# A change to a kernel

A Trainium2 kernel in raw Bass. Each change is traced through the code before it is run; then its result is given, and at the end why.

## The inputs

From the reference program:

~~~python
D_MODEL = 1024
BATCH = 1
SEQ = 256
DEPTH = 1
MEM_LEN = 256
HEAD_DIM = 64
LRU_WIDTH = D_MODEL // 2
LRU_BLOCKS = 8
LRU_BLOCK_W = LRU_WIDTH // LRU_BLOCKS
CONV_W = 4
LRU_C = 8.0
MOBA_HEADS = 4
MOBA_WIDTH = MOBA_HEADS * HEAD_DIM
MOBA_BLOCK = 256
MOBA_TOPK = 3
Q_CHUNK = 128
MEM_HEADS = 4
MEM_WIDTH = MEM_HEADS * HEAD_DIM
MIX_WIDTH = LRU_WIDTH + MOBA_WIDTH + MEM_WIDTH
IN_WIDTH = 2 * LRU_WIDTH + 3 * MOBA_WIDTH + MEM_WIDTH
D_FF = ((8 * D_MODEL // 3 + 127) // 128) * 128
NORM_EPS = 1e-6
DEPTH_2 = 2
CONV_DIM = 512
CONV_WIDTH = 3
NSA_HEADS = 8
NSA_GROUPS = 2
HEADS_PER_GROUP = NSA_HEADS // NSA_GROUPS
ROT_DIM = HEAD_DIM // 4
ROPE_THETA = 500000.0
CMP_BLOCK = 32
CMP_STRIDE = 16
CMP_HIDDEN = 256
SLC_BLOCK = 64
N_SELECT = 16
WINDOW = 512
MEM_HEAD_DIM = 128
D_FF_2 = 2816
Q_BLOCK = 128
EPS = 1e-6
NEG = -1e30
BIG = 1e30
MIX_IN = 3 * CONV_DIM + NSA_HEADS * HEAD_DIM + 6 * NSA_GROUPS * HEAD_DIM + 3 * NSA_HEADS + MEM_HEADS * MEM_HEAD_DIM + 3 * D_MODEL
def setup_inputs(seed=0):
    out = dict(first_inputs(seed))
    for name, value in second_inputs(seed + 1).items():
        if name != "x":
            out[name + "_2"] = value
    return out
def setup_inputs(seed=0):
    import zlib
    import numpy as np
    out = dict(_drawn_inputs(seed))
    spreads = {}
    factors = {'ffn1_norm': 3.093,
     'mix_norm': 3.153,
     'mem_norm': 8.0,
     'lru_a_b': 55.08,
     'lru_x_b': 46.236,
     'moba_q_norm': 8.0,
     'moba_k_norm': 8.0,
     'mem_q_norm': 8.0,
     'mem_k_norm': 8.0,
     'ffn2_norm': 10.843,
     'mem_norm_2': 39.869,
     'cmp_pos_k_2': 64.0,
     'cmp_k_b1_2': 200.0,
     'cmp_v_b1_2': 200.0,
     'lru_conv_b': 4.967,
     'ffn1_norm_pre_2': 38.467,
     'ffn1_norm_post_2': 55.275,
     'mix_norm_post_2': 30.786,
     'cmp_pos_v_2': 8.0,
     'cmp_k_w1_2': 8.0,
     'cmp_k_w2_2': 8.0,
     'cmp_v_w1_2': 8.0,
     'cmp_v_w2_2': 8.0,
     'w_branch_nsa_2': 6.361,
     'ffn2_norm_pre_2': 44.349,
     'ffn2_norm_post_2': 64.0,
     'conv_w_2': 4.635,
     'w_branch_conv_2': 4.719}
    for name, (base, spread) in spreads.items():
        noise = np.random.default_rng([zlib.crc32(name.encode()), seed]).standard_normal(out[name].shape)
        drawn = base * np.exp(spread * noise) if base else spread * noise
        out[name] = __import__('jax').numpy.asarray(drawn.astype(out[name].dtype))
    for name, factor in factors.items():
        out[name] = (out[name] * factor).astype(out[name].dtype)
    return out
~~~

## The kernel

This version passes the check below. Parts that the changes do not touch are left out, as marked.

~~~python
from contextlib import ExitStack
import numpy as np
import concourse.bass as bass
from concourse import mybir
F32 = mybir.dt.float32
F32R = mybir.dt.float32r
I32 = mybir.dt.int32
ALU = mybir.AluOpType
ACT = mybir.ActivationFunctionType
AX_X = mybir.AxisListType.X
P = 128
T = 256
TT = T // P
D = 1024
KD = D // P
# ... lines 16 to 22 left out
HD = 64
MEM_HD = 128
# ... lines 25 to 28 left out
CMP_BLOCK, CMP_STRIDE = 32, 16
N_CMP = T // CMP_STRIDE - 1
CMP_HIDDEN = 256
CMP_PAIRS = CMP_BLOCK // 2
GROUPS = 2
NSA_HEADS = 8
GATES = 3 * NSA_HEADS
COLS = 32
# ... lines 37 to 39 left out
UNIT = 2048
# ... lines 41 to 52 left out
L_KV, L_Q, L_KVS, L_QMEM, L_STEPS = L_CONV + 6, L_CONV + 7, L_CONV + 9, L_CONV + 11, L_CONV + 13
L_MERGE = [L_STEPS + k for k in (0, 3, 6, 7)] + [L_STEPS + k for k in range(8, 16)]
# ... lines 55 to 63 left out
F_MEMK, F_MEMV, F_CONV, F_KV, F_GATE, F_Q, F_GATE_T, F_KVS, F_QMEM, F_PLAIN = 0, 2, 4, 10, 11, 12, 14, 15, (17, 20), 18
F_MERGE = [21, 24, 29, 32] + list(range(34, 42))
F_CMP, F_HID, F_ROT, F_KCVC, F_FILLS = (22, 27), (26, 31), (23, 25, 28, 30), 33, 42
assert F1_FILLS % 3 == 0 and F_FILLS % 3 == 0
S1_GATE, S1_SMALL = 0, 8
# ... lines 69 to 89 stand in the diff
    at = 0
    for name, width in widths:
        table[name] = (at, width)
        at += width
# ... lines 94 to 102 left out
class Section:
    def __init__(self, layer=None):
        self.layer = layer
    def at(self, first, per_layer, k):
        return k if self.layer is None else self.layer * per_layer + (first + k)
    def unit(self, n):
        return self.at(B1_UNITS, L_UNITS, n)
    def slot(self, n):
# ... lines 111 to 115 left out
    def fill(self, f):
        return self.at(F1_FILLS, F_FILLS, f)
def wait(eng, sem, value):
    if not isinstance(value, int) or value > 0:
        eng.wait_ge(sem, value)
# ... lines 121 to 124 left out
        self.sec, self.n = sec, 0
# ... lines 126 to 131 left out
    def link(self, ins):
        self.after(self.mark(ins))
# ... lines 134 to 137 left out
    def __init__(self, q, k, v, bias, scale, keys, causal, m, row, tile, first, last, factor=None):
        self.q, self.k, self.v, self.bias, self.scale = q, k, v, bias, scale
        self.keys, self.causal, self.m, self.row = keys, causal, m, row
        self.tile, self.first, self.last, self.factor = tile, first, last, factor
        self.key_tiles = -(-keys // P)
        self.tile_done = last and (m == P or row > 0)
    def width(self, i):
        return min(self.keys, P * (i + 1)) if self.causal else self.keys
    def rows(self, kt):
        return min(P, self.keys - P * kt)
    def span(self, kt):
        return P * kt if self.causal else 0
    def blocks(self):
        return [(kt, i, T * kt + P * i - self.span(kt))
                for kt in range(self.key_tiles) for i in range(TT) if P * i >= self.span(kt)]
    def pt_width(self):
        return T * self.key_tiles - sum(self.span(kt) for kt in range(self.key_tiles))
def build(nc, stream, b1_params, l_params, post_in, x_in, xT_in, mem1_in, mem1T_in, mem2_in, mem2T_in, pos_in, const_in, alibi_in, out):
    with ExitStack() as ctx:
# ... lines 157 to 162 left out
        def place(name, shape, start, dtype=F32):
            return nc.alloc_sbuf_tensor_at(name, shape, dtype, offset=start).ap()
        def new(name, shape, dtype=F32):
            return place(name, shape, room(4 * int(np.prod(shape[1:]))), dtype)
# ... lines 167 to 172 left out
        r_scaled = room(8192)
        xs = place("xs", [P, TT, D], r_scaled)
        heads1 = place("heads1", [P, TT, 16, HD], r_scaled)
        rot = place("rot", [P, TT, 16, HD], r_scaled)
# ... lines 177 to 197 left out
        conv_y = place("conv_y", [P, 4, T], r_big + 12288 + 4160)
        merge = place("merge", [P, 3 * KD * T], r_big)
# ... lines 200 to 207 left out
        br_hi = [place(f"br_hi{b}", [P, 4, T], r_mix + 8192 * (2 - b), F32R) for b in range(3)]
# ... lines 209 to 222 left out
        probT_odd = place("probT_odd", [P, 2, 512], r_qmem)
        v_sb = new("v_sb", [P, TT, 2, P])
        r_prob = room(4096)
        prob = place("prob", [P, 2, TT, T], r_prob)
# ... lines 227 to 229 left out
        br_t = place("br_t", [P, 2, 512], r_prob)
# ... lines 231 to 236 stand in the diff
        cmp_rows_at = plan["at"]
        cmp_rows = [new(f"cmp_rows{c}", [P, CMP_HIDDEN]) for c in range(2)]
# ... lines 239 to 245 stand in the diff
        trig = new("trig", [P, 2, TT, ROT])
        sums = new("sums", [P, 32])
        var = new("var", [P, 32])
        rstd = new("rstd", [P, 32])
        ysums = new("ysums", [P, 2 * TT])
        neg_half = new("neg_half", [P, 32])
        minus_one = new("minus_one", [P, LRU_TILES])
        norm_eps = new("norm_eps", [P, TT])
        half_rstd = new("half_rstd", [P, TT])
# ... lines 255 to 261 stand in the diff
        hid_u = [new(f"hid_u{c}", [P, 2, GROUPS * N_CMP]) for c in range(2)]
# ... lines 263 to 271 left out
        ident = cst("ident")
        causal = cst("causal")
        cmp_mask = cst("cmp_mask").rearrange("p (i n) -> p i n", i=TT)
        def psum(name):
            return ctx.enter_context(nc.psum_tensor(name, [P, 4, 512], F32))
        acc = psum("acc")
        work = psum("work")
# ... lines 279 to 293 left out
        zero_set, memx_ready = sem("zero_set"), sem("memx_ready")
# ... lines 295 to 302 left out
        small_ready, evac_done, row_first = sem("small_ready"), sem("evac_done"), sem("row_first")
        qk_ready, scored, exp_ready, p_ready = sem("qk_ready"), sem("scored"), sem("exp_ready"), sem("p_ready")
        pT_ready, pT_copied = sem("pT_ready"), sem("pT_copied")
        values_done, tile_hi, tile_lo = sem("values_done"), sem("tile_hi"), sem("tile_lo")
# ... lines 307 to 316 left out
        conv_ready, convhi_ready, convlo_ready = sem("conv_ready"), sem("convhi_ready"), sem("convlo_ready")
# ... lines 318 to 326 left out
        JOBS = (8, 28)
        PAIRS = (4, 14)
        TILES = (4, 8)
        PIECES = (2, NSA_HEADS + 1)
        def jobs_of(sec):
            if sec.layer is None:
# ... lines 333 to 341 left out
                for h in range(4):
                    made.append(Job(
                        q=lambda i, h=h: head(2, h)[:, P * i:P * i + P], k=lambda n, h=h: head(3, h)[:, 0:n],
                        v=lambda kt, h=h: memv[:, kt, T + HD * h:T + HD * h + HD],
                        bias=lambda i, n: cst("zero").to_broadcast([P, n]), scale=HD ** -0.5, keys=T,
# ... lines 347 to 349 left out
            for h in range(4):
                made.append(Job(
                    q=lambda i, h=h: qmemT[:, h, P * i:P * i + P], k=lambda n, h=h: memkT[:, h, 0:n],
                    v=lambda kt, h=h: memv[:, kt, MEM_HD * h:MEM_HD * h + MEM_HD],
                    bias=lambda i, n: cst("zero").to_broadcast([P, n]), scale=MEM_HD ** -0.5, keys=T, causal=False,
                    m=MEM_HD, row=0, tile=h, first=True, last=True))
            def nsa(h, s):
                g, pair, row = h // (NSA_HEADS // GROUPS), h // 2, HD * (h % 2)
                rows = slice(row, row + HD)
                common = dict(scale=HD ** -0.5, m=HD, row=row, tile=4 + pair)
                if s < 2:
                    return Job(
                        q=lambda i: headT[rows, pair, P * i:P * i + P],
                        k=lambda n: headT[rows, 4 + 2 * s + g, 0:n],
                        v=lambda kt: v_sb[:, kt, s, HD * g:HD * g + HD],
                        bias=lambda i, n: causal[:, P * i:P * i + n], keys=T, causal=True,
                        first=s == 0, last=False,
                        factor=lambda i: gates[:, i, 3 * h + 1 + s:3 * h + 2 + s], **common)
# ... lines 368 to 374 stand in the diff
                for s in range(3):
                    made += [nsa(2 * t, s), nsa(2 * t + 1, s)]
# ... lines 377 to 386 stand in the diff
            return acc[:, 3, T * (t % 2):T * (t % 2) + T]
        def head_bank(name):
            return acc[:, EARLY_HEADS.index(name), :] if name in EARLY_HEADS else work[:, F1_MEMQ % 3, :]
# ... lines 390 to 516 left out
        def _(act):
# ... lines 518 to 523 left out
            def high_piece(sec, n, begin, end):
                s = sec.slot(n)
                if begin == 0:
                    act.wait_ge(unit_used, sec.unit(n - RING + 1))
                    act.wait_ge(landed[s], sec.landed(n))
                nc.scalar.activation(hi[:, s, begin:end], raw[:, s, begin:end], ACT.Copy).then_inc(hi_ready if end == UNIT else hi_piece, 1)
# ... lines 530 to 583 left out
            def ffn(sec, u0, k, begin=None, mem_gain=None, more=True, middle=None):
# ... lines 585 to 645 left out
                nc.scalar.activation(hT_last[0].rearrange("p f t -> p (f t)"), h_sb, ACT.Copy).then_inc(hThi_ready, 1)
# ... lines 647 to 651 left out
            def post_sums(sec, r, n, i, cs=range(2)):
                for c in cs:
                    sums_ready(act, sec, r, n, i, c)
                    nc.scalar.activation(xs[:, i, cols(c)], acc[:, 2 * i + c, :], ACT.Square,
                                         accum_out=ysums[:, 2 * i + c:2 * i + c + 1]).then_inc(ysq_ready, 1)
# ... lines 657 to 667 left out
            def copy_out(bank, dst, func=ACT.Copy):
                nc.scalar.activation(dst, bank, func).then_inc(evac_done, 1)
            def pair(tile, w):
                return tile[:, 2 * w:2 * w + 2, :].rearrange("p c t -> p (c t)")
# ... lines 672 to 685 stand in the diff
                    nc.scalar.activation(tile_dst(sec, job.tile)[0], tile_bank(sec, job.tile), ACT.Copy).then_inc(tile_hi, 1)
            sec = Section()
            act.dma_start(params[:, 0:KD * 3], b1_params[:, 0:KD * 3]).then_inc(gains_loaded, 16)
            act.dma_start(ident, const_in[:, 0:P]).then_inc(ident_loaded, 16)
# ... lines 690 to 707 left out
            def mem_squares(sec):
                act.wait_ge(mem_loaded, sec.at(32, 32, 32))
                for i in range(TT):
                    nc.scalar.activation(xs[:, i, :], mem_in[:, i, :], ACT.Square, accum_out=sums[:, i:i + 1]).then_inc(sq_ready, 1)
# ... lines 712 to 722 left out
            nc.scalar.activation(lam_t[:, 1, :], lam_t[:, 0, :], ACT.Exp).then_inc(lam_exp, 1)
            for w in range(2):
                bank = by_unit(sec, F1_LRU_X + w, B1_LRU_X + w)
                nc.scalar.activation(lru_in[:, 2 * w:2 * w + 2, CONV_W - 1:], bank.rearrange("p (c t) -> p c t", c=2),
                                     ACT.Copy).then_inc(evac_done, 1)
# ... lines 728 to 802 left out
            for layer in range(LAYERS):
# ... lines 804 to 835 left out
                ins.then_inc(evac_done, 1)
# ... lines 837 to 842 left out
                nc.scalar.activation(gates.rearrange("p i n -> p (i n)"), bank[:, 0:TT * GATES], ACT.Sigmoid).then_inc(evac_done, 1)
                split_high(sec, L_KVS + 2)
                act.wait_ge(evac_done, sec.fill(F_Q + TT))
# ... lines 846 to 848 left out
                for i in range(TT):
                    bank = by_rows(sec, F_KVS, L_KVS + 1, i, 2).rearrange("p (s kv g d) -> p s kv g d", s=2, kv=2, g=GROUPS)
# ... lines 851 to 853 left out
                    nc.scalar.activation(v_sb[:, i, :, :].rearrange("p s (g d) -> p s g d", g=GROUPS),
                                         bank[:, :, 1, :, :], ACT.Copy).then_inc(evac_done, 1)
# ... lines 856 to 862 left out
                def merge_out(w):
                    copy_out(by_unit(sec, F_MERGE[w], L_MERGE[w]), merge[:, 512 * w:512 * w + 512])
                def step_work(kind, k):
                    if kind == "merge":
                        if k == 2:
                            merge_out(k)
                        split_high(sec, L_MERGE[k] + 2)
                        if k == 0:
                            for h in range(2):
# ... lines 872 to 878 stand in the diff
                        copy_out(by_unit(sec, F_CMP[k], L_CMP[k] + 1)[:, 0:CMP_HIDDEN], cmp_rows[k])
                    elif kind == "hid":
                        bank = by_small(sec, F_HID[k], S_HID[k])
                        for t in range(2):
                            ins = nc.scalar.activation(hid_x[k][:, t, :], bank[:, GROUPS * N_CMP * t:GROUPS * N_CMP * (t + 1)],
                                                       ACT.Identity, bias=lp(("k_b1", "v_b1")[k])[:, t:t + 1])
                        ins.then_inc(evac_done, 1)
                    elif kind == "rot":
                        copy_out(by_small(sec, F_ROT[k], S_ROT[k]), pair(headT, k))
# ... lines 888 to 895 stand in the diff
                def sigmoid(b):
                    g = merge[:, KD * T * b:KD * T * (b + 1)]
# ... lines 898 to 928 stand in the diff
                sigmoid(BRANCHES[2])
                for w in range(3, 6):
                    split_high(sec, L_BR + w + 2)
                for c in range(4):
                    act.wait_ge(merged_ready, layer * 4 + c + 1)
                    nc.scalar.activation(pair(merged_hi, c), pair(merged, c), ACT.Copy).then_inc(mhi_ready, 1)
# ... lines 935 to 954 left out
        def _(dve):
# ... lines 956 to 964 left out
            def low_piece(sec, n, begin, end, count):
                s = sec.slot(n)
                if end == UNIT:
                    dve.wait_ge(hi_ready, sec.unit(n + 1))
                else:
                    dve.wait_ge(hi_piece, sec.at(*PIECES, count))
                ins = nc.vector.tensor_tensor(lo[:, s, begin:end], raw[:, s, begin:end], hi[:, s, begin:end].bitcast(F32), ALU.subtract)
                if end == UNIT:
                    ins.then_inc(lo_ready, 1)
# ... lines 974 to 1123 left out
            def post_residual(sec, r, p, scale, i, eps, between=None):
# ... lines 1125 to 1136 left out
                for c in range(2):
                    step.after(scaled[c])
# ... lines 1139 to 1170 stand in the diff
                first_split_low(r)
# ... lines 1172 to 1191 left out
            def head_roots(first, n, scratch=squares):
                for i in range(TT):
                    part, square = heads1[:, i, first:first + n, :], scratch[:, i, 0:n, :]
# ... lines 1195 to 1209 left out
            for half in range(2):
                split_low(sec, B1_LRU_X + half + 3)
                dve.wait_ge(evac_done, F1_LRU_X + half + 1)
# ... lines 1213 to 1321 left out
            for layer in range(LAYERS):
# ... lines 1323 to 1351 left out
                dve.wait_ge(evac_done, sec.fill(F_KV))
# ... lines 1353 to 1370 left out
                dve.wait_ge(evac_done, sec.fill(F_GATE_T + 1))
# ... lines 1372 to 1386 left out
                def step_work(kind, k):
                    if kind == "merge":
# ... lines 1389 to 1397 stand in the diff
                    step.link(nc.vector.tensor_scalar(hid_u[k], hid_u[k], GELU_CUBE, 1.0, ALU.mult, ALU.add))
                    nc.vector.tensor_tensor(hid_u[k], hid_u[k], hid_x[k], ALU.mult).then_inc(cube_ready, 1)
                def hid_gated(k):
                    dve.wait_ge(tanh_ready, layer * 2 + k + 1)
# ... lines 1402 to 1408 stand in the diff
                    elif p == 1:
# ... lines 1410 to 1432 stand in the diff
                    dve.wait_ge(mhi_ready, layer * 4 + c + 1)
                    c2 = slice(2 * c, 2 * c + 2)
                    nc.vector.tensor_tensor(merged_lo[:, c2, :], merged[:, c2, :], merged_hi[:, c2, :].bitcast(F32),
                                            ALU.subtract).then_inc(mlo_ready, 1)
                for w in range(6):
# ... lines 1438 to 1445 stand in the diff
                    dve.wait_ge(gate_ready, layer * 3 + b + 1)
                    for k in range(2):
# ... lines 1448 to 1452 left out
                        bank = br_bank(w, k).rearrange("p (c t) -> p c t", c=2)
                        g = gate[:, BRANCHES[b], c, :]
                        if b == 0:
                            nc.vector.tensor_tensor(merged[:, c, :], bank, g, ALU.mult).then_inc(br_read, 1)
                            continue
                        t = br_t[:, k, :].rearrange("p (c t) -> p c t", c=2)
                        nc.vector.tensor_tensor(t, bank, g, ALU.mult).then_inc(br_read, 1)
# ... lines 1460 to 1484 left out
        def _(pe):
# ... lines 1486 to 1512 left out
            def rows(sec, n, f, a=(xT_hi, xT_lo)):
                for half in range(2):
                    rows_unit(sec, n, f, half, a)
# ... lines 1516 to 1598 left out
            def channels(sec, n, f, trip=0, a=(xT_hi, xT_lo), begin=0, end=2 * KD):
                if begin == 0:
                    bank_free(sec, f, trip)
                    parts_ready(sec, n, trip)
                last = channel_steps(sec, work[:, f % 3, :], n, a, begin, end)
                if end == 2 * KD:
                    last.then_inc(unit_used, 1)
# ... lines 1606 to 1711 left out
            def output(sec, n, a, ready, following, first=0):
# ... lines 1713 to 1721 left out
                for i in range(TT):
                    for c in range(2):
# ... lines 1724 to 1729 left out
                        elif i == 1:
# ... lines 1731 to 1743 stand in the diff
                for n in pair_of(p):
# ... lines 1745 to 1758 stand in the diff
                pe.wait_ge(pT_copied, sec.at(*JOBS, b + 1))
                banks = 2 if sec.layer is None else 1
                if jobs[a].first and jobs[a].tile >= banks:
                    pe.wait_ge(tile_lo, sec.at(*TILES, jobs[a].tile + 1 - banks))
                tiles = range(jobs[a].key_tiles)
                order = [(n, kt) for n in (a, b) for kt in tiles] if jobs[a].m == P else [(n, kt) for kt in tiles for n in (a, b)]
# ... lines 1765 to 1770 stand in the diff
                nc.tensor.matmul(work[:, 0, 0:P], norm_row[:, 0:P], norm_row[:, 0:P], start=True, stop=True)
# ... lines 1772 to 1790 left out
            def head_turn(name):
                kind = HEADS[name]
# ... lines 1793 to 1809 left out
            for p in range(len(jobs) // 2):
# ... lines 1811 to 1817 left out
                if p + 1 < len(jobs) // 2:
                    if p + 1 == 2:
                        pe.wait_ge(evac_done, F1_MEMQ + 1)
# ... lines 1821 to 1833 left out
            for layer in range(LAYERS):
# ... lines 1835 to 1888 left out
                def compressed_out():
                    k_w2, v_w2 = (lp(name).rearrange("p (t d) -> p t d", t=2) for name in ("k_w2", "v_w2"))
                    pe.wait_ge(evac_done, sec.fill(F_HID[1] + 1))
                    assert F_HID[1] >= F_KCVC - 3
                    pe.wait_ge(hid_ready, layer * 2 + 2)
                    for t in range(2):
                        nc.tensor.matmul(work[:, F_KCVC % 3, 0:GROUPS * N_CMP], k_w2[:, t, :], hid[0][:, t, :],
                                         start=t == 0, stop=t == 1)
                    for g in range(GROUPS):
                        for t in range(2):
                            last = nc.tensor.matmul(work[0:N_CMP, F_KCVC % 3, T + HD * g:T + HD * g + HD],
                                                    hid[1][:, t, N_CMP * g:N_CMP * g + N_CMP], v_w2[:, t, :],
                                                    start=t == 0, stop=t == 1)
                    last.then_inc(small_ready, 1)
                def step_work(kind, k):
                    if kind == "merge":
                        channels(sec, L_MERGE[k], F_MERGE[k])
                    elif kind == "cmp":
                        compressed(k)
                    elif kind == "hid":
                        hidden(k)
                    elif kind == "rot":
                        pe.wait_ge(rot_ready, layer + 1)
                        if k % 2:
                            bank_free(sec, F_HID[k // 2])
                        transposes(sec, F_ROT[k], lambda c, i: rot[:, i, 4 * k + 2 * c:4 * k + 2 * c + 2, :].rearrange("p h d -> p (h d)"))
# ... lines 1915 to 1937 stand in the diff
                        pe.wait_ge(br_read, layer * 12 + (2 * w - 2))
                    parts_ready(sec, n)
# ... lines 1940 to 1948 left out
                    last.then_inc(unit_used, 1)
# ... lines 1950 to 1956 stand in the diff
                pe.wait_ge(tile_lo, sec.at(*TILES, TILES[1]))
# ... lines 1958 to 1971 left out
def turn_parts():
    rest, parts = TURN, []
    for bits in (5, 14, 23):
        part = np.floor(rest * 2.0 ** bits) / 2.0 ** bits
# ... lines 1976 to 2002 left out
def output_units(w, first=0):
# ... lines 2004 to 2014 left out
        at, n = table[name]
# ... lines 2016 to 2022 left out
        at = 64 * (n % 2)
# ... lines 2024 to 2029 left out
        at, n = CONST[name]
# ... lines 2031 to 2099 left out
    ins = [nc.dram_tensor(name, a.shape, mybir.dt.from_np(a.dtype), kind="ExternalInput").ap() for name, a in arrays.items()]
# ... lines 2101 to 2104 left out
~~~

## The check

Each version is built for the chip and then run in the instruction-level simulator with its race detector on. The run must end, and the outputs must be finite and agree with the reference within bounds. A version can fail by a data race, a semaphore race, a deadlock, NaN or inf, wrong values, a read of memory that it has not written, or a refusal by the build. The simulator fills memory that was never written with NaN and refuses most reads of bytes that still belong to an earlier tile. The race detector takes semaphore waits and drains, with what follows from them, as order. Queue order serves between TensorE's matmuls and transposes, except in the row-tile case below; on another engine it does not order a compute instruction's write after an earlier compute instruction's read, whatever the distance. It also counts as data races, when nothing orders them, two engines on one PSUM bank and 32-partition quadrant, reads included; two matmuls from different row tiles of one tiling mode into one bank and quadrant; and two Pool instructions in which different Q7 cores both read or both write the same 16 partitions, the cores being counted from each operand's start partition. A wait on an engine's compute instruction covers its earlier compute instructions. Most reads of SBUF or PSUM bytes last written under another tensor's name are refused, padding included.

## Change 1, to the kernel above

~~~diff
--- before.py
+++ after.py
@@ -69,21 +69,18 @@
 S1_HEADS = {"q": 4, "k": 5, "mem_k": 6, "mem_q": 7}
 S_GATE, S_GATE_T, S_PLAIN, S_ROT, S_HID, S_KCVC, S_SMALL = 0, 1, 2, (4, 5, 7, 8), (6, 9), 10, 11
 STEP_WORK = {0: (("cmp", 0), ("rot", 0), ("merge", 1), ("rot", 1), ("hid", 0)),
-             1: (("cmp", 1), ("rot", 2), ("merge", 2), ("rot", 3), ("hid", 1), ("merge", 3)),
-             3: (("kcvc", 0),)}
-GELU_STEPS = {1: 0, 2: 1}
+             1: (("cmp", 1), ("rot", 2), ("merge", 2), ("rot", 3), ("hid", 1), ("merge", 3))}
 GELU_CUBE, GELU_SCALE = 0.044715, float(np.sqrt(2.0 / np.pi))
 HEADS = {"q": 0, "k": 1, "mem_q": 2, "mem_k": 3}
 EARLY_HEADS = ("q", "k", "mem_k")
-FIRST_NSA = 2
-CONV_STEP = 3
 CONV_FREE = 8
-def merge_parts(p):
-    if p < FIRST_NSA:
-        return ()
-    t, b = divmod(p - FIRST_NSA, 3)
-    first = 4 + 2 * t
-    return (((first, 0, 11),), ((first, 11, 2 * KD), (first + 1, 0, 6)), ((first + 1, 6, 2 * KD),))[b]
+MERGE3_CUT = 9
+NSA_PLAN = {0: (13, 18, 23), 1: (13, 23, 23), 2: (13, 23, 23), 3: (13, 23, 23)}
+def merge_pieces(t, begin, end):
+    for half in range(2):
+        a, b = max(begin - 2 * KD * half, 0), min(end - 2 * KD * half, 2 * KD)
+        if a < b:
+            yield 4 + 2 * t + half, a, b
 BRANCHES = (0, 2, 1)
 B1P, LP = {}, {}
 def columns(table, widths):
@@ -231,6 +228,8 @@
         r_pT = room(4096)
         squares = place("squares", [P, TT, 16, HD], r_prob)
         probT = place("probT", [P, 2, 512], r_pT)
+        prob_far = place("prob_far", [P, 2, TT, T], r_scaled)
+        probT_far = place("probT_far", [P, 2, 512], r_scaled + 4096)
         q_sb = place("q_sb", [P, TT, 512], r_pT)
         hT_last = [place(f"hT_last_{part}", [P, 2, T], r_pT + 2048 * n, F32R) for n, part in enumerate(("hi", "lo"))]
         const = new("const", [P, CONST_N])
@@ -239,7 +238,7 @@
         gate_rows = place("gate_rows", [P, T], cmp_rows_at)
         hid = [new(f"hid{c}", [P, 2, GROUPS * N_CMP]) for c in range(2)]
         kcT = new("kcT", [P, GROUPS * N_CMP])
-        vc = new("vc", [P, GROUPS, HD])
+        vc = new("vc", [P, GROUPS, 2, HD])
         gates = new("gates", [P, TT, GATES])
         pos_i = new("pos_i", [P, TT], I32)
         angle = new("angle", [P, 6, TT * ROT])
@@ -255,7 +254,7 @@
         norm_row = new("norm_row", [P, T])
         row_scale = new("row_scale", [P, TT])
         mem_row = new("mem_row", [P, T])
-        soft = new("soft", [P, 2, 3, TT])
+        soft = new("soft", [P, 6, 3, TT])
         passed = new("passed", [P, LAYERS * len(L_EXACT)])
         lam_t = new("lam_t", [P, 7, LRU_TILES])
         hid_x = [new(f"hid_x{c}", [P, 2, GROUPS * N_CMP]) for c in range(2)]
@@ -368,7 +367,7 @@
                 return Job(
                     q=lambda i: qT[rows, pair, P * i:P * i + P],
                     k=lambda n: kcT[rows, N_CMP * g:N_CMP * g + n],
-                    v=lambda kt: vc[0:N_CMP, g, :], bias=lambda i, n: cmp_mask[:, i, 0:n], keys=N_CMP,
+                    v=lambda kt: vc[:, g, :, :].rearrange("p h d -> p (h d)"), bias=lambda i, n: cmp_mask[:, i, 0:n], keys=N_CMP,
                     causal=False, first=False, last=True,
                     factor=lambda i: gates[:, i, 3 * h:3 * h + 1], **common)
             for t in range(NSA_HEADS // 2):
@@ -377,10 +376,29 @@
             return made
         def pair_of(p):
             return (2 * p, 2 * p + 1)
-        def score_bank(n):
-            return work[:, 3, :] if n % 4 == 3 else acc[:, n % 4, :]
+        def nsa_slot(sec, n):
+            return None if sec.layer is None or n < 4 else (n - 4) % 6
+        def prob_of(sec, n, i):
+            slot = nsa_slot(sec, n)
+            if slot is None:
+                return prob[:, n % 2, i, :]
+            if slot >= 4:
+                return prob[:, i, 0, P + COLS * (slot - 4):P + COLS * (slot - 4) + N_CMP]
+            return (prob, prob_far)[slot // 2][:, slot % 2, i, :]
+        def soft_of(sec, n, k):
+            slot = nsa_slot(sec, n)
+            return soft[:, n % 2 if slot is None else slot, k, :]
+        def score_bank(k):
+            return work[:, 3, :] if k % 4 == 3 else acc[:, k % 4, :]
+        def score_of(sec, n, i, w):
+            slot = nsa_slot(sec, n)
+            if slot is None:
+                return score_bank(n)[:, T * i:T * i + w]
+            if slot >= 4:
+                return score_bank(slot - 2)[:, P + COLS * i:P + COLS * i + w]
+            return score_bank(slot)[:, T * i:T * i + w]
         def probs(sec, n):
-            return probT_odd if sec.layer is None and n // 2 % 2 else probT
+            return (probT, probT_odd if sec.layer is None else probT_far)[n // 2 % 2]
         def tile_bank(sec, t):
             if sec.layer is None:
                 return (acc[:, 3, 0:T], work[:, 0, 0:T])[t % 2]
@@ -672,14 +690,21 @@
             def exps(sec, n, job):
                 for i in range(TT):
                     act.wait_ge(scored, sec.at(2 * JOBS[0], 2 * JOBS[1], 2 * n + i + 1))
-                    p = prob[:, n % 2, i, 0:job.width(i)]
-                    nc.scalar.activation(p, p, ACT.Exp, bias=soft[:, n % 2, 0, i:i + 1], scale=-1.0,
-                                         accum_out=soft[:, n % 2, 1, i:i + 1]).then_inc(exp_ready, 1)
+                    p = prob_of(sec, n, i)[:, 0:job.width(i)]
+                    nc.scalar.activation(p, p, ACT.Exp, bias=soft_of(sec, n, 0)[:, i:i + 1], scale=-1.0,
+                                         accum_out=soft_of(sec, n, 1)[:, i:i + 1]).then_inc(exp_ready, 1)
             def copy_pT(sec, n, job):
                 act.wait_ge(pT_ready, sec.at(*JOBS, n + 1))
-                wait(act, values_done, n // 2 - 1 if sec.layer is None else sec.at(*PAIRS, n // 2))
+                if sec.layer is None:
+                    wait(act, values_done, n // 2 - 1)
                 r, w = job.rows(0), job.pt_width()
                 nc.scalar.activation(probs(sec, n)[0:r, n % 2, 0:w], score_bank(n)[0:r, 0:w], ACT.Copy).then_inc(pT_copied, 1)
+            def copy_nsa(sec, t, slot, w):
+                turned = slot + 1 if slot < 2 else 2 * slot
+                act.wait_ge(pT_ready, sec.at(*JOBS, 4 + 6 * t + turned))
+                act.wait_ge(values_done, sec.at(*PAIRS, 2 + 3 * t))
+                nc.scalar.activation((probT, probT_far)[slot // 2][:, slot % 2, 0:w], score_bank(slot)[:, 0:w],
+                                     ACT.Copy).then_inc(pT_copied, 1 if slot < 2 else 2)
             def high_tile(sec, n, job):
                 if job.tile_done:
                     act.wait_ge(values_done, sec.at(*PAIRS, n // 2 + 1))
@@ -872,7 +897,7 @@
                                 high_piece(sec, L_MERGE[1], UNIT // 2 * h, UNIT // 2 * (h + 1))
                         elif k == 1:
                             split_high(sec, L_CMP[k] + 2)
-                        if k != 2:
+                        if k < 2:
                             merge_out(k)
                     elif kind == "cmp":
                         split_high(sec, L_CMP[k] + 3)
@@ -888,8 +913,11 @@
                     else:
                         bank = by_small(sec, F_KCVC, S_KCVC)
                         nc.scalar.activation(kcT, bank[:, 0:GROUPS * N_CMP], ACT.Copy, scale=0.5)
-                        nc.scalar.activation(vc[0:N_CMP, :, :].rearrange("p g d -> p (g d)"), bank[0:N_CMP, T:T + GROUPS * HD],
-                                             ACT.Copy, scale=0.5).then_inc(evac_done, 1)
+                        for h in range(2):
+                            ins = nc.scalar.activation(vc[COLS * h:COLS * h + N_CMP, :, h, :],
+                                                       bank[0:N_CMP, T:T + GROUPS * HD].rearrange("p (g d) -> p g d", g=GROUPS),
+                                                       ACT.Copy, scale=0.5)
+                        ins.then_inc(evac_done, 1)
                 def hid_tanh(k):
                     act.wait_ge(cube_ready, layer * 2 + k + 1)
                     nc.scalar.activation(hid_u[k], hid_u[k], ACT.Tanh, scale=GELU_SCALE).then_inc(tanh_ready, 1)
@@ -898,31 +926,54 @@
                     nc.scalar.activation(g, g, ACT.Sigmoid).then_inc(gate_ready, 1)
                 jobs = jobs_of(sec)
                 step_work("merge", 0)
-                for p in range(len(jobs) // 2):
+                for p in range(2):
                     for n in pair_of(p):
                         exps(sec, n, jobs[n])
-                    if p in GELU_STEPS:
-                        hid_tanh(GELU_STEPS[p])
+                    if p == 1:
+                        hid_tanh(0)
                     for kind, k in STEP_WORK.get(p, ()):
                         step_work(kind, k)
-                    for w, begin, end in merge_parts(p):
-                        high_piece(sec, L_MERGE[w] + 2, P * begin, P * end)
-                        if end == 2 * KD:
-                            if w == CONV_FREE:
-                                act.wait_ge(convlo_ready, layer + 1)
-                            merge_out(w)
-                    if p == CONV_STEP:
-                        nc.scalar.activation(br_hi[0], conv_y, ACT.Copy).then_inc(convhi_ready, 1)
                     for n in pair_of(p):
                         copy_pT(sec, n, jobs[n])
-                    if p:
-                        for n in pair_of(p - 1):
-                            high_tile(sec, n, jobs[n])
+                for n in pair_of(0):
+                    high_tile(sec, n, jobs[n])
+                merge_out(3)
+                for n in pair_of(1):
+                    high_tile(sec, n, jobs[n])
+                def merge_high(w):
+                    for h in range(2):
+                        high_piece(sec, L_MERGE[w] + 2, UNIT // 2 * h, UNIT // 2 * (h + 1))
+                for t in range(NSA_HEADS // 2):
+                    first = 4 + 6 * t
+                    for n in range(first, first + 4):
+                        exps(sec, n, jobs[n])
+                    if t == 0:
+                        hid_tanh(1)
+                        step_work("kcvc", 0)
+                    else:
+                        for n in range(first + 4, first + 6):
+                            exps(sec, n, jobs[n])
+                    for slot in range(2):
+                        copy_nsa(sec, t, slot, T + P)
+                    if t == 0:
+                        for n in range(first + 4, first + 6):
+                            exps(sec, n, jobs[n])
+                    merge_high(4 + 2 * t)
+                    for slot in range(2, 4):
+                        copy_nsa(sec, t, slot, 2 * T)
+                    if 4 + 2 * t == CONV_FREE:
+                        act.wait_ge(convlo_ready, layer + 1)
+                    merge_out(4 + 2 * t)
+                    merge_high(5 + 2 * t)
+                    merge_out(5 + 2 * t)
+                    if t + 1 < NSA_HEADS // 2:
+                        high_tile(sec, first + 5, jobs[first + 5])
+                    if t == 0:
+                        nc.scalar.activation(br_hi[0], conv_y, ACT.Copy).then_inc(convhi_ready, 1)
                 act.wait_ge(evac_done, sec.fill(F_FILLS))
                 sigmoid(BRANCHES[0])
                 split_high(sec, L_BR + 2)
-                for n in pair_of(p):
-                    high_tile(sec, n, jobs[n])
+                high_tile(sec, first + 5, jobs[first + 5])
                 split_high(sec, L_BR + 3)
                 sigmoid(BRANCHES[1])
                 split_high(sec, L_BR + 4)
@@ -1139,32 +1190,34 @@
                     nc.vector.scalar_tensor_tensor(x[:, i, cols(c)], xs[:, i, cols(c)], rstd[:, 2 + i:3 + i], x[:, i, cols(c)],
                                                    ALU.mult, ALU.add).then_inc(x_ready, 1)
             def score(sec, n, job):
-                dve.wait_ge(qk_ready, sec.at(*JOBS, n + 1))
-                nc.vector.memset(soft[:, n % 2, 2, :], 0.0)
+                late = nsa_slot(sec, n) in (2, 3) and n > 4 + 6
+                dve.wait_ge(qk_ready, sec.at(*JOBS, n // 2 * 2 + 4 if late else n + 1))
+                nc.vector.memset(soft_of(sec, n, 2), 0.0)
                 for i in range(TT):
                     w = job.width(i)
                     nc.vector.tensor_tensor_reduce(
-                        out=prob[:, n % 2, i, 0:w], in0=score_bank(n)[:, T * i:T * i + w], in1=job.bias(i, w),
+                        out=prob_of(sec, n, i)[:, 0:w], in0=score_of(sec, n, i, w), in1=job.bias(i, w),
                         scale=-job.scale, scalar=BIG, op0=ALU.add, op1=ALU.min,
-                        accum_out=soft[:, n % 2, 0, i:i + 1]).then_inc(scored, 1)
+                        accum_out=soft_of(sec, n, 0)[:, i:i + 1]).then_inc(scored, 1)
             def normalise(sec, n, job):
                 dve.wait_ge(exp_ready, sec.at(2 * JOBS[0], 2 * JOBS[1], 2 * n + 2))
-                step.link(nc.vector.reciprocal(soft[:, n % 2, 2, :], soft[:, n % 2, 1, :]))
+                step.link(nc.vector.reciprocal(soft_of(sec, n, 2), soft_of(sec, n, 1)))
                 for i in range(TT):
-                    p = prob[:, n % 2, i, 0:job.width(i)]
+                    p, part = prob_of(sec, n, i)[:, 0:job.width(i)], soft_of(sec, n, 2)[:, i:i + 1]
                     if job.factor is None:
-                        ins = nc.vector.tensor_scalar(p, p, soft[:, n % 2, 2, i:i + 1], None, ALU.mult)
+                        ins = nc.vector.tensor_scalar(p, p, part, None, ALU.mult)
                     else:
-                        ins = nc.vector.tensor_scalar(p, p, soft[:, n % 2, 2, i:i + 1], job.factor(i), ALU.mult, ALU.mult)
+                        ins = nc.vector.tensor_scalar(p, p, part, job.factor(i), ALU.mult, ALU.mult)
                     ins.then_inc(p_ready, 1)
             def low_tile(sec, job):
                 if job.tile_done:
-                    dve.wait_ge(tile_hi, sec.at(*TILES, job.tile + 1))
+                    dve.wait_ge(tile_hi, sec.at(*TILES, job.tile + 1 if job.m < P else job.tile // 2 * 2 + 2))
                     high, low = tile_dst(sec, job.tile)
                     nc.vector.tensor_tensor(low, tile_bank(sec, job.tile), high.bitcast(F32), ALU.subtract).then_inc(tile_lo, 1)
             sec = Section()
             step.enter(sec)
             nc.vector.memset(norm_row, 0.0).then_inc(zero_set, 1)
+            nc.vector.memset(vc, 0.0).then_inc(zero_set, 1)
             dve.wait_ge(gains_loaded, 16)
             for r in range(4):
                 first_x_low(r)
@@ -1389,9 +1442,9 @@
                         split_low(sec, L_MERGE[k] + 2)
                     elif kind == "cmp":
                         split_low(sec, L_CMP[k] + 3)
-                def merge_low(p):
-                    for w, begin, end in merge_parts(p):
-                        low_piece(sec, L_MERGE[w] + 2, P * begin, P * end, w - 4 + 2)
+                def merge_low(w):
+                    for h in range(2):
+                        low_piece(sec, L_MERGE[w] + 2, UNIT // 2 * h, UNIT // 2 * (h + 1), w - 4 + 2)
                 def hid_cube(k):
                     dve.wait_ge(evac_done, sec.fill(F_HID[k] + 1))
                     step.link(nc.vector.tensor_tensor(hid_u[k], hid_x[k], hid_x[k], ALU.mult))
@@ -1402,7 +1455,7 @@
                     nc.vector.scalar_tensor_tensor(hid[k], hid_u[k], 1.0, hid_x[k], ALU.add, ALU.mult).then_inc(hid_ready, 1)
                 jobs = jobs_of(sec)
                 step_work("merge", 0)
-                for p in range(len(jobs) // 2):
+                for p in range(2):
                     if p == 0:
                         for h in range(2):
                             low_piece(sec, L_MERGE[1], UNIT // 2 * h, UNIT // 2 * (h + 1), 1)
@@ -1410,23 +1463,42 @@
                         split_low(sec, L_CMP[p] + 2)
                     for n in pair_of(p):
                         score(sec, n, jobs[n])
-                    if p in GELU_STEPS:
-                        hid_cube(GELU_STEPS[p])
+                    if p == 1:
+                        hid_cube(0)
                     for n in pair_of(p):
                         normalise(sec, n, jobs[n])
-                    if p in GELU_STEPS:
-                        hid_gated(GELU_STEPS[p])
-                    if p > 1:
-                        for n in pair_of(p - 2):
+                    if p == 1:
+                        hid_gated(0)
+                    for kind, k in STEP_WORK[p]:
+                        step_work(kind, k)
+                for n in pair_of(0):
+                    low_tile(sec, jobs[n])
+                for t in range(NSA_HEADS // 2):
+                    first = 4 + 6 * t
+                    for n in range(first, first + (4 if t == 0 else 6)):
+                        score(sec, n, jobs[n])
+                    if t == 0:
+                        for n in pair_of(1):
                             low_tile(sec, jobs[n])
-                    for kind, k in STEP_WORK.get(p, ()):
-                        step_work(kind, k)
-                    merge_low(p)
-                    if p == CONV_STEP + 1:
+                        hid_cube(1)
+                    for n in range(first, first + 2):
+                        normalise(sec, n, jobs[n])
+                    if t == 0:
+                        hid_gated(1)
+                    for n in range(first + 2, first + 4):
+                        normalise(sec, n, jobs[n])
+                    if t == 0:
+                        for n in range(first + 4, first + 6):
+                            score(sec, n, jobs[n])
+                    for n in range(first + 4, first + 6):
+                        normalise(sec, n, jobs[n])
+                    merge_low(4 + 2 * t)
+                    if t == 1:
                         dve.wait_ge(convhi_ready, layer + 1)
                         nc.vector.tensor_tensor(br_lo[0], conv_y, br_hi[0].bitcast(F32), ALU.subtract).then_inc(convlo_ready, 1)
-                for n in pair_of(p - 1):
-                    low_tile(sec, jobs[n])
+                    merge_low(5 + 2 * t)
+                    if t + 1 < NSA_HEADS // 2:
+                        low_tile(sec, jobs[first + 5])
                 partial = []
                 gate = merge.rearrange("p (b c t) -> p b c t", b=3, c=KD)
                 def merged_low(c):
@@ -1438,8 +1510,7 @@
                     split_low(sec, L_BR + w + 2)
                     b, half = w // 2, w % 2
                     if w == 1:
-                        for n in pair_of(p):
-                            low_tile(sec, jobs[n])
+                        low_tile(sec, jobs[first + 5])
                     if w == 5:
                         merged_low(0)
                         merged_low(1)
@@ -1731,13 +1802,15 @@
                             last.then_inc(unit_used, 1)
             def scores(sec, p, jobs):
                 a, b = pair_of(p)
-                if p >= 2:
+                if sec.layer is not None and p >= 2:
+                    pe.wait_ge(pT_copied, sec.at(*JOBS, 4 + 6 * ((p - 2) // 3)))
+                elif p >= 2:
                     pe.wait_ge(pT_copied, sec.at(*JOBS, b - 3))
                 for i in range(TT):
                     for n in (a, b):
                         job = jobs[n]
                         w = job.width(i)
-                        last = nc.tensor.matmul(score_bank(n)[:, T * i:T * i + w], job.q(i), job.k(w), start=True, stop=True)
+                        last = nc.tensor.matmul(score_of(sec, n, i, w), job.q(i), job.k(w), start=True, stop=True)
                         if i == TT - 1:
                             last.then_inc(qk_ready, 1)
             def turn(sec, p, jobs):
@@ -1745,14 +1818,23 @@
                     job = jobs[n]
                     pe.wait_ge(p_ready, sec.at(2 * JOBS[0], 2 * JOBS[1], 2 * n + 2))
                     for kt, i, at in job.blocks():
-                        r = job.rows(kt)
-                        last = nc.tensor.transpose(score_bank(n)[0:r, at:at + P], prob[:, n % 2, i, P * kt:P * kt + r], ident)
+                        last = nc.tensor.transpose(score_bank(n)[:, at:at + P], prob_of(sec, n, i)[:, P * kt:P * kt + P], ident)
                     last.then_inc(pT_ready, 1)
+            def turn_nsa(sec, t, s, jobs):
+                for slot in (2 * s, 2 * s + 1):
+                    n = 4 + 6 * t + slot
+                    pe.wait_ge(p_ready, sec.at(2 * JOBS[0], 2 * JOBS[1], 2 * (n + 1 if s == 0 else 4 + 6 * t + 6)))
+                    bank = score_bank(slot)
+                    for kt, i, at in jobs[n].blocks():
+                        last = nc.tensor.transpose(bank[:, at:at + P], prob_of(sec, n, i)[:, P * kt:P * kt + P], ident)
+                    if s == 1:
+                        last = nc.tensor.transpose(bank[:, T + P:2 * T], prob[:, slot - 2, 0, P:2 * P], ident)
+                    last.then_inc(pT_ready, 1 + s)
             def value(job, n, kt):
-                r, span = job.rows(kt), job.span(kt)
+                span = job.span(kt)
                 at = sum(T - job.span(k) for k in range(kt))
                 y = tile_bank(sec, job.tile)[job.row:job.row + job.m, span:T]
-                return nc.tensor.matmul(y, job.v(kt), probs(sec, n)[0:r, n % 2, at:at + T - span],
+                return nc.tensor.matmul(y, job.v(kt), probs(sec, n)[:, n % 2, at:at + T - span],
                                         start=job.first and kt == 0, stop=job.last and kt == job.key_tiles - 1)
             def values(sec, p, jobs):
                 a, b = pair_of(p)
@@ -1765,6 +1847,21 @@
                 for n, kt in order:
                     last = value(jobs[n], n, kt)
                 last.then_inc(values_done, 1)
+            def values_nsa(sec, t, jobs):
+                first = 4 + 6 * t
+                pe.wait_ge(pT_copied, sec.at(*JOBS, first + 6))
+                pe.wait_ge(tile_lo, sec.at(*TILES, 4 + t))
+                y = tile_bank(sec, 4 + t)
+                nc.tensor.matmul(y, jobs[first + 4].v(0), probT_far[:, :, T + P:2 * T], start=True, stop=False)
+                for s in range(2):
+                    for kt in ((0, 1), (1, 0))[s]:
+                        for slot in (2 * s, 2 * s + 1):
+                            job = jobs[first + slot]
+                            span = job.span(kt)
+                            last = nc.tensor.matmul(y[job.row:job.row + HD, span:T], job.v(kt),
+                                                    (probT, probT_far)[s][:, slot % 2, T * kt:T * kt + T - span],
+                                                    start=False, stop=(s, kt) == (1, 0))
+                last.then_inc(values_done, 3)
             sec = Section()
             pe.wait_ge(zero_set, 1)
             for _ in range(FIRST_FILLERS):
@@ -1915,23 +2012,43 @@
                     else:
                         compressed_out()
                 assert F_HID[0] - 2 > F_CMP[0] and F_ROT[3] + 1 >= F_HID[1] - 2 > F_CMP[1]
-                operands = {0: F_QMEM[1] + 1, FIRST_NSA: F_ROT[3] + 1, FIRST_NSA + 2: F_KCVC + 1}
                 jobs = jobs_of(sec)
                 step_work("merge", 0)
-                pe.wait_ge(evac_done, sec.fill(operands[0]))
+                pe.wait_ge(evac_done, sec.fill(F_QMEM[1] + 1))
                 scores(sec, 0, jobs)
-                for p in range(len(jobs) // 2):
-                    for kind, k in STEP_WORK.get(p, ()):
-                        step_work(kind, k)
-                    for w, begin, end in merge_parts(p):
-                        channels(sec, L_MERGE[w], F_MERGE[w], begin=begin, end=end)
+                for p in range(2):
+                    for kind, k in STEP_WORK[p]:
+                        if (kind, k) == ("merge", 3):
+                            channels(sec, L_MERGE[k], F_MERGE[k], end=MERGE3_CUT)
+                        else:
+                            step_work(kind, k)
                     turn(sec, p, jobs)
-                    if p:
-                        values(sec, p - 1, jobs)
-                    if p + 1 < len(jobs) // 2:
-                        if p + 1 in operands:
-                            pe.wait_ge(evac_done, sec.fill(operands[p + 1]))
-                        scores(sec, p + 1, jobs)
+                    if p == 0:
+                        scores(sec, 1, jobs)
+                values(sec, 0, jobs)
+                channels(sec, L_MERGE[3], F_MERGE[3], begin=MERGE3_CUT)
+                values(sec, 1, jobs)
+                pe.wait_ge(evac_done, sec.fill(F_ROT[3] + 1))
+                def merged_steps(t, begin, end):
+                    for w, a, b in merge_pieces(t, begin, end):
+                        channels(sec, L_MERGE[w], F_MERGE[w], begin=a, end=b)
+                for t in range(NSA_HEADS // 2):
+                    cut = NSA_PLAN[t]
+                    for b in range(2 if t == 0 else 3):
+                        scores(sec, 2 + 3 * t + b, jobs)
+                    merged_steps(t, 0, cut[0])
+                    if t == 0:
+                        compressed_out()
+                    turn_nsa(sec, t, 0, jobs)
+                    merged_steps(t, cut[0], cut[1])
+                    if t == 0:
+                        pe.wait_ge(evac_done, sec.fill(F_KCVC + 1))
+                        pe.wait_ge(scored, sec.at(2 * JOBS[0], 2 * JOBS[1], 2 * (4 + 4)))
+                        scores(sec, 4, jobs)
+                    merged_steps(t, cut[1], cut[2])
+                    turn_nsa(sec, t, 1, jobs)
+                    merged_steps(t, cut[2], 4 * KD)
+                    values_nsa(sec, t, jobs)
                 def branch(w):
                     b, n = BRANCHES[w // 2], L_BR + w
                     if w >= 2:
@@ -1950,7 +2067,6 @@
                 pe.wait_ge(convlo_ready, layer + 1)
                 pe.wait_ge(evac_done, sec.fill(F_FILLS))
                 branch(0)
-                values(sec, p, jobs)
                 branch(1)
                 branch(2)
                 branch(3)
~~~

### Trace

1. Hunks in order.
   - Tables: `STEP_WORK` loses step 3. `MERGE3_CUT`, `NSA_PLAN` and `merge_pieces` replace `merge_parts`.
   - Memory: `prob_far` and `probT_far` are placed over `r_scaled`. `vc` becomes [P,2,2,64] (+512 B) and `soft` gets 6 slots (+96 B).
   - Helpers: `nsa_slot`, `prob_of`, `soft_of`, `score_of`; `probs` alternates `probT`/`probT_far`.
   - ScalarE: `copy_nsa`, two-block `vc` evacuation, new per-tile loop.
   - VectorE: `late` wait in `score`, pairwise wait in `low_tile`, `vc` memset on `zero_set`, new loop.
   - TensorE: new wait in `scores`, `turn_nsa`, `values_nsa`, new loop.

2. Geometry of the new buffers. `prob_far` takes 2·2·256·4 = 4096 B at `r_scaled`. `probT_far` takes 2·512·4 = 4096 B at +4096. Both fit `room(8192)`. The other growth is about 608 B, and the total cannot be formed from the printed lines.

3. Does `probT_far` overwrite `rot` while it is still read? Its first writer is `copy_pT` for n=2,3. ScalarE runs that after `STEP_WORK[1]`, which holds `("rot", 3)`, so it has already waited for the last transposes out of `rot`. VectorE writes `prob_far` first at n=6, behind `qk_ready`, and TensorE issues those scores after `pe.wait_ge(evac_done, sec.fill(F_ROT[3] + 1))`. VectorE's reads of `heads1` come before `rot_ready`, so they are covered. Later `xs` users rewrite before reading in the printed lines; other users of `r_scaled` are left out.

4. Packed compressed probabilities. Slots 4 and 5 write `prob[:, i, 0, P+32*(slot-4):...+15]`: columns 128–142 and 160–174 of the i=0 plane of `prob[:, i]`. Causal slots 0 and 1 have width 128 at i=0, so these columns are free. The whole 128-column block is then transposed. Are the gaps unwritten, or last written as `squares` or `br_t`? Memory jobs n=0..3 have width 256 and write all of `prob` under its own name in each layer, so the gaps hold finite stale probabilities. They meet zero rows of `vc`: `nc.vector.memset(vc, 0.0)` runs once, and ScalarE writes only rows 0–14 (h=0 columns) and 32–46 (h=1 columns). The products are zero.

5. Values. `turn_nsa` with s=1 puts `prob[:, 0]` (i=0) in bank slot 2 and `prob[:, 1]` (i=1) in slot 3, both at columns 384–511. Causal blocks land at 0, 128 and 256, so all 512 copied columns were written. The 384 columns copied for slots 0 and 1 were too. The first matmul has K=128, M=128, and 2·128 moving columns into the 256-wide `y`. It starts the group over both heads. Later ones use `start=False` on row halves at columns from `span`; the Trainium skill's PSUM page says a write without the first flag adds where the bit is set, and every bit was set by the first. The closing (s=1, kt=0) covers columns 0–255 of both halves. The row tile is the same throughout, as K is 128.

6. Score banks 2 and 3 are shared by slots 2/3 and 4/5. Slots 2/3 use columns 0–127 and 256–511; the compressed scores use 128–142 and 160–174. Can VectorE read while TensorE writes there? At t=0, TensorE waits `scored` 2·8 = 16, so n=4..7 are read before `scores(4)`. At t=1, `late` makes n=12 wait for `qk_ready` 16, which includes n=14 and 15. At t=3, n=24 waits 28, the last job. Slots 4/5 read later still. In t=0, score n=8 reads bank 2 at count 9, while TensorE may still write only bank 3 for n=9.

7. Counts. `pT_ready` per tile: 1+1+2+2 = 6; `copy_nsa` waits for 1, 2, 4, 6. `pT_copied` also gains 6, ending at 4+24 = 28. `values_done`: 2+3·4 = 14. `high_tile` on n=9 waits for 9//2+1 = 5 = 2+3. `hi_piece` gets one per `merge_high` call plus one for `L_MERGE[1]`: 9, matching `PIECES`. Evacuations on ScalarE run 27, 28, 29, 30, 31, then merge 3 (32), `kcvc` (33), merges 34 to 41: in fill order, with `k < 2` keeping merges 2 and 3 from a second copy.

8. Reuse across tiles. `scores` at tile t waits `pT_copied` 4+6t, so all earlier transposes of `prob` and `prob_far` are over, and normalisation before them. VectorE's new writes, including the `soft` memsets, follow `qk_ready`; the chain orders them after its own earlier reads. `copy_nsa` waits `values_done` 2+3t before overwriting `probT` or `probT_far`. The waits removed from `copy_pT` for n=2,3 are answered by the separate buffer; for n=0,1 the previous layer's values are long ordered.

9. The tile bank, acc bank 3. Memory tiles 0 and 1 are written together; ScalarE copies both and VectorE waits `job.tile // 2 * 2 + 2` = 2, so the two readers never meet. `values(1)` waits `tile_lo` 2. `values_nsa` waits 4+t, so the other half is free of readers. In the first section m is 64, so the old wait stands.

10. Deadlock, t=0. TensorE: scores n=4..7, 13 steps, `compressed_out`, which needs `hid_ready`. VectorE: score 4..7, low tiles 2 and 3 (ScalarE's highs come before its loop), cube, normalise 4 and 5 (exps done), gated after tanh. ScalarE: exps 4..7, tanh, `kcvc`. TensorE then turns 0/1, does steps 13–17, waits evacuation 34, and scores 8 and 9; ScalarE has copied slots 0/1 and awaits them. VectorE normalises them, TensorE turns 2/3, finishes w=5, and runs values. ScalarE reaches `merge_out(5)` before the high tile, so no cycle is left there. Merge 3 completes after `values(0)`, which needs only copies 1 and 2. The ring depth is left out; unit +11 needs at most an earlier, completed unit if it is 3 or more.

11. Conv. ScalarE writes `br_hi[0]` after t=0; VectorE subtracts in t=1; ScalarE waits `convlo_ready` before `merge_out(8)`, whose bytes 16384–18431 are the first to meet `conv_y` at 16448. Merges 6 and 7 end at 16384.

12. `zero_set` now reaches 2, but both increments come from VectorE in order, and the printed wait asks for 1. The `vc` copy shifts partitions 0–14 to 32–46, starting on a quadrant; no printed rule forbids it, though the Trainium skill does not state its legality for ScalarE. The 3-D moving operand has the 256 elements of `y`; whether the builder minds the split is not shown.

13. Tail. The last `values_nsa` waits 28 copies before `branch(0)`, so score banks are free; tile 7's high and low keep their old places around `split_high`. `br_t` over `prob` follows these matmuls.

14. Weighing. No fault was followed to failure. The riskiest access is the compressed score written into banks 2 and 3 beside slots 2/3; it is closed by the `scored` wait at t=0 and the `late` wait after. Residual risk lies in unseen space, other users of `r_scaled`, and builder rules. The forecast is a pass.

Verdict before the run: it passes the check (chance of passing: 82 in 100).

### Result

The version passed the check. It also gave the right result on a Trainium2 chip.

## Why change 1 passed

A near version failed with a data race:

~~~text
PsumBankConflict: PSUM bank conflict (core 0): DVE READ(acc) and the earlier Activation READ(acc) both use PSUM bank 3, partitions 0-31, and nothing orders them: the earlier instruction is Activation instruction #466 and engine DVE is only synchronized with Activation instructions through #465.
Prior Instruction I-1231 : ACT Activation wait:S[values_done]>=5 out=[dt.float32r@br_hi2_86_set+256:[[1024, 128], [1, 256]]] in=[dt.float32@acc_set+1792:[[2048, 128], [1, 256]], 0, 1, 0] func=ActivationFunctionType.Copy  update:S[tile_hi]++1
[cut]
~~~

From that version to this one:

~~~diff
--- before.py
+++ after.py
@@ -1191,5 +1191,6 @@
                                                    ALU.mult, ALU.add).then_inc(x_ready, 1)
             def score(sec, n, job):
-                dve.wait_ge(qk_ready, sec.at(*JOBS, n + 1))
+                late = nsa_slot(sec, n) in (2, 3) and n > 4 + 6
+                dve.wait_ge(qk_ready, sec.at(*JOBS, n // 2 * 2 + 4 if late else n + 1))
                 nc.vector.memset(soft_of(sec, n, 2), 0.0)
                 for i in range(TT):
@@ -1211,5 +1212,5 @@
             def low_tile(sec, job):
                 if job.tile_done:
-                    dve.wait_ge(tile_hi, sec.at(*TILES, job.tile + 1))
+                    dve.wait_ge(tile_hi, sec.at(*TILES, job.tile + 1 if job.m < P else job.tile // 2 * 2 + 2))
                     high, low = tile_dst(sec, job.tile)
                     nc.vector.tensor_tensor(low, tile_bank(sec, job.tile), high.bitcast(F32), ALU.subtract).then_inc(tile_lo, 1)
@@ -2043,4 +2044,5 @@
                     if t == 0:
                         pe.wait_ge(evac_done, sec.fill(F_KCVC + 1))
+                        pe.wait_ge(scored, sec.at(2 * JOBS[0], 2 * JOBS[1], 2 * (4 + 4)))
                         scores(sec, 4, jobs)
                     merged_steps(t, cut[1], cut[2])
~~~

The easiest place to break is acc bank 3. `acc[:, 3, T * (t % 2):T * (t % 2) + T]` puts memory tiles 0 and 1 in its two halves, and one pair of jobs finishes both. ScalarE copies tile 0, then tile 1.

In the near version VectorE's `low_tile` for tile 0 waited only for `job.tile + 1` = 1. It could therefore read the bank during the copy of tile 1. The message fits: the ScalarE copy reads `acc_set+1792` (3·512 + 256, the upper half) and waits for `values_done` 5, which is layer 0, pair 0. VectorE is synchronized only through #465, one before #466. The message does not print the VectorE instruction; it is likely tile 0's subtract.

`job.tile // 2 * 2 + 2` asks for both copies, 2 and then 4. The rule is the check's, one bank and quadrant, reads included. The Trainium skill's PSUM page agrees: ScalarE-read with VectorE-read raised the collision error on trn2.

The old kernel kept `job.tile + 1` safely. There `low_tile` for pair 0 followed `normalise` of pair 2, whose exps ScalarE runs after both copies. The new loop calls it before that.

The `late` wait keeps shared score banks apart in the same way. A version lacking only that was not run.

The trace in hindsight. The forecast was right. Step 9 decided it: both memory tiles sit in one bank, and the wait for 2 keeps "the two readers" from meeting. It did not say that the changed order had removed the older protection. Step 6 correctly closed the score-bank sharing: 16 for n=12 and 28 for n=24.

Step 2's space total, step 3's other users of `r_scaled` and step 10's ring depth rested on left-out lines. The pass settles these for this build, along with step 12's doubts about the shifted copy into `vc` and the split moving operand. The correct chip run supports those two operand forms on hardware as well.

To carry over. When a reordering moves a PSUM read earlier, check which waits used to cover the other engine's accesses to the whole bank. A wait for one half's own copy does not cover a later copy of the other half.
